# A change to a kernel

A Trainium2 kernel in raw Bass. Each change is traced through the code before it is run; then its result is given, and at the end why.

## The inputs

From the reference program:

~~~python
D_MODEL = 1024
BATCH = 1
SEQ = 512
DEPTH = 1
N_META = 16
ATT_HEADS = 4
ATT_HEAD_DIM = 64
ATT_V_DIM = 2 * ATT_HEAD_DIM
REC_HEADS = 4
REC_DK = 128
REC_DV = 128
ATT_WIDTH = ATT_HEADS * ATT_V_DIM
REC_WIDTH = REC_HEADS * REC_DV
MIX_WIDTH = ATT_WIDTH + REC_WIDTH
COL_SIZES = (
    ATT_HEADS * 2 * ATT_HEAD_DIM,
    ATT_HEADS * 2 * ATT_HEAD_DIM,
    ATT_WIDTH,
    REC_HEADS * REC_DK,
    REC_HEADS * REC_DK,
    REC_WIDTH,
    REC_WIDTH,
)
IN_COLS = sum(COL_SIZES)
SPLIT_POINTS = tuple(int(v) for v in np.cumsum(COL_SIZES)[:-1])
Q_BLOCK = 128
REC_CHUNK = 64
ROPE_THETA = 10000.0
PEER_HEADS = 8
PEER_QUERY_DIM = 256
N_KEYS = 128
N_EXPERTS = N_KEYS * N_KEYS
PEER_TOPK = 16
PEER_BLOCK = 128
EPS = 1e-6
CHUNK = 64
N_HEADS_SB = 8
HEAD_DIM_SB = 64
D_SB = N_HEADS_SB * HEAD_DIM_SB
N_GROUPS_SGU = 8
GROUP_DIM_SGU = 64
D_SGU = N_GROUPS_SGU * GROUP_DIM_SGU
SGU_CHUNK = 128
IN_WIDTHS = (D_SB, D_SB, D_SB, D_SB, D_SGU, D_SGU, D_SGU, D_MODEL, D_MODEL)
def setup_inputs(seed=0):
    out = dict(first_inputs(seed))
    for name, value in second_inputs(seed + 1).items():
        if name != "x":
            out[name + "_2"] = value
    return out
def setup_inputs(seed=0):
    import zlib
    import numpy as np
    out = dict(_drawn_inputs(seed))
    spreads = {}
    factors = {'rec_norm_w': 9.238,
     'diff_lambda_k2': 5.903,
     'diff_subln_w': 2.716,
     'sgu_ln_g_2': 3.324,
     'sgu_ln_b_2': 3.339,
     'b_spatial_2': 2.982,
     'diff_lambda_q1': 2.971,
     'ffn_norm_w': 3.597}
    for name, (base, spread) in spreads.items():
        noise = np.random.default_rng([zlib.crc32(name.encode()), seed]).standard_normal(out[name].shape)
        drawn = base * np.exp(spread * noise) if base else spread * noise
        out[name] = __import__('jax').numpy.asarray(drawn.astype(out[name].dtype))
    for name, factor in factors.items():
        out[name] = (out[name] * factor).astype(out[name].dtype)
    return out
~~~

## The kernel

This version passes the check below. Parts that the changes do not touch are left out, as marked.

~~~python
import math
from contextlib import ExitStack
import numpy as np
import concourse.bass as bass
from concourse import mybir
ALU = mybir.AluOpType
ACT = mybir.ActivationFunctionType
AXX = mybir.AxisListType.X
F32 = mybir.dt.float32
U32 = mybir.dt.uint32
I32 = mybir.dt.int32
P = 128
D = 1024
KT = D // P
SEQ = 512
NB = SEQ // P
NM = 16
T = NM + SEQ
W = 512
HA, DH = 4, 64
# ... lines 21 to 24 left out
TOP = 16
SLOTS = HP * TOP
TG = 2
TOK = P // TG
BATCH = 2
PER_HEAD = TOP // BATCH
PER_BLOCK = HP * PER_HEAD
RING = 8
LEAD = 2
HEADS = NB * HP
GATHERS = HEADS * TOP
H2, DH2 = 8, 64
NG, GC = 8, 64
EPS = 1e-6
NEG = -1e30
FMIN = -3.4028234663852886e38
LAM0 = 0.2
# ... lines 42 to 47 stand in the diff
GROUP_OF = {b: g for g in PRE for b in g}
POST_OF = {b: g for g in POST for b in g}
KEYS = [0, 1, (2, 3)]
KEYS_OF = {0: 0, 1: 1, 2: (2, 3), 3: (2, 3)}
# ... lines 52 to 58 stand in the diff
    n = heads_per_unit(b)
    return [2 * (n * u % (H2 // 2) + m) + n * u // (H2 // 2) for m in range(n)]
def units2(g):
    return [(b, u) for b in g for u in range(H2 // heads_per_unit(b))]
def tiles(name, g, *more):
    return [(name, g, *more, i) for i in range(4)]
# ... lines 65 to 67 left out
    rows, used = [], 0
    for r, row in enumerate(chain):
# ... lines 70 to 78 left out
    rows = [[] for _ in range(n)]
# ... lines 80 to 91 left out
    rows = [[("n0", g[0])], [("norm1", g[0])] + [("n0", b) for b in g[1:]]] + [[("norm1", b)] for b in g[1:]]
# ... lines 93 to 107 left out
    units = [(b, hh) for b in g for hh in range(HA)]
# ... lines 109 to 112 left out
        last, every = 2 * (HA * (k + 1) - 1) + 3, 1 if b == g[-1] else 2
# ... lines 114 to 124 left out
    rows = [[("n0", b)], [("norm1", b)], rf, [("fs", g)], rq[0:2], [("lam",)], rq[2:4], [("f", b)], [("fq", g)]]
# ... lines 126 to 135 left out
    first, second = key_steps(0, 0)[0:3], key_steps(0, 0)[3:6]
# ... lines 137 to 150 left out
def second_rows(g):
    n = 2 // len(g)
    rows = shared(tiles("q2", g) + tiles("k2", g), 7 // n)
# ... lines 154 to 158 left out
    gate = pairs_of(tiles("za", g), n)
# ... lines 160 to 164 left out
    for r, row in enumerate(att):
# ... lines 166 to 179 left out
    wo = tiles("wo", g, 0) + tiles("wo", g, 1)
# ... lines 181 to 184 left out
    wo = shared(wo, 6)
    for i, name in enumerate(("n1", "m1", "n2")):
        wo[2 + i] = wo[2 + i] + [(name, b)]
# ... lines 188 to 212 stand in the diff
    name, g, i = s[0], s[1], s[-1]
    nb = len(g) if isinstance(g, tuple) else 1
# ... lines 215 to 223 left out
    if name in ("ua", "ud"):
        return 0, (nb if i == 1 else 0), 1
    b = g
# ... lines 227 to 234 stand in the diff
    if len(s) == 1:
        return 0
# ... lines 237 to 254 left out
    for i, (row, w) in enumerate(zip(rows, work)):
# ... lines 256 to 266 left out
        elif s[0] in ("us", "ue"):
            self.scores = s[0] == "us"
        elif s[0] in ("zs", "zd"):
            self.rows = s[0] == "zs"
        elif s[0] in ("out", "wo", "ua", "ud"):
# ... lines 272 to 274 left out
    for row in ticks:
# ... lines 276 to 283 left out
    chosen, last = [[] for _ in ticks], 0
# ... lines 285 to 304 left out
def make_plan():
    first = [("consts",)] + flat(opening_rows()) + opening_keys()
# ... lines 307 to 313 left out
    rows = input_rows(3) + [[], []]
    for i, row in enumerate(normal_rows2(1)):
# ... lines 316 to 321 left out
    for k in range(n):
        b = k // PER_BLOCK
        out += [("dots", k), ("gelu", k)]
        if k % PER_BLOCK == 0 and b:
            out.append(("take", b - 1))
        g = k // PER_HEAD + LEAD
# ... lines 328 to 334 stand in the diff
def ends():
    a, b, w, a_at, b_at, freed, loads = 0, 0, 0, {}, {}, [], []
    for s in PLAN:
        ua, ub, ut = use(s)
# ... lines 339 to 341 left out
        if ut:
# ... lines 343 to 345 left out
            elif ub:
                freed.append(("b", b))
            else:
                w += 1
# ... lines 350 to 355 stand in the diff
        if s[0] in ("n0", "xn", "n1", "n2"):
            free[s] = last
        elif s[0] == "n3" or s[0] == "norm1" and s[1] == GROUP_OF[s[1]][0]:
# ... lines 359 to 363 left out
class Arena:
    def __init__(self, tensor, at, end):
        self.tensor, self.at, self.end = tensor, at, end
    def take(self, n):
        ap = self.tensor[:, self.at:self.at + n]
        self.at += n
        assert self.at <= self.end, (self.at, self.end)
        return ap
def cut(ap, *dims):
    names = "abcd"[:len(dims)]
    return ap.rearrange(f"p ({' '.join(names)}) -> p {' '.join(names)}", **dict(zip(names, dims)))
def build(nc, t, out):
    ctx = ExitStack()
    with ctx:
        def sb(name, words, dt=F32):
            return ctx.enter_context(nc.sbuf_tensor(name, [P, words], dt))
        def sem(name):
            return ctx.enter_context(nc.semaphore(name))
        psum_a = [ctx.enter_context(nc.psum_tensor(f"pa{i}", [P, 512], F32)) for i in range(RA)]
        psum_b = [ctx.enter_context(nc.psum_tensor(f"pb{i}", [P, 512], F32)) for i in range(RB)]
        psum_y = [ctx.enter_context(nc.psum_tensor(f"py{i}", [P, 512], F32)) for i in range(2)]
        ident = sb("ident", P)[:, :]
        tri = sb("tri", P)[:, :]
        stri = sb("stri", P)[:, :]
        h1 = cut(sb("h1", NB * D)[:, :], NB, D)
        an = sb("an", D)[:, :]
        wbuf = cut(sb("wbuf", NW * TILE)[:, :], NW, TILE)
        ring = sb("uv_rows", RING * 2 * D)
        uv_rows = cut(ring[:, :], RING, 2 * D)
        xrep = cut(sb("xrep", 2 * TG * D)[:, :], 2, TG, D)
        sc = cut(sb("sc", 2 * W)[:, :], 2, W)
        xnT = cut(sb("xnT", KT * P)[:, :], KT, P)
# ... lines 396 to 402 stand in the diff
        ffnwT = small.take(KT)
        sublnw = small.take(1)
# ... lines 405 to 409 left out
        lbt = cut(small.take(3 * HR), 3, HR)
        neg_lam = small.take(1)
# ... lines 412 to 418 stand in the diff
        gst = cut(small.take(3 * NG), 3, NG)
        mx = cut(small.take(4), 2, 2)
# ... lines 421 to 428 left out
        iota = small.take(TOP)
        token_mask = small.take(TOK)
# ... lines 431 to 436 stand in the diff
        sv = cut(tk.take(2 * TOP), 2, TOP)
# ... lines 438 to 454 left out
        S = p1.take(W)
# ... lines 456 to 493 left out
        k2T = cut(p3.take(4 * SEQ), 4, SEQ)
        v2 = cut(p3.take(NB * W), NB, W)
# ... lines 496 to 498 left out
        hT_words = p3.take(KT * P * GM2)
        q2_words = p3.take(4 * P * GM2)
        vb = cut(p3.take(W * GM2), GM2, W)
        o2_za_words = p3.take(2 * W * GM2)
        o2, za = cut(o2_za_words[:, 0:W * GM2], GM2, W), cut(o2_za_words[:, W * GM2:], GM2, W)
        zone2 = p3.take(9 * W)
        zs = cut(zone2[:, 0:2 * W], 2, W)
# ... lines 506 to 510 left out
        ub = cut(zone2[:, 0:W * GM2], GM2, W)
        zb = cut(zone2[:, 2 * W:2 * W + W * GM2], GM2, W)
        yT_words = zone2[:, 0:KT * P * GM2]
        merged = cut(zone2[:, 4 * W:4 * W + D * GM2], GM2, D)
        up_t = zone2[:, 8 * W:9 * W]
        norm_w = zone2[:, 0:D]
        xn2T = cut(o2_za_words, KT, 2 * P)
        qp2 = cut(zone2[:, 6 * W:8 * W], 4, 2 * P)
# ... lines 519 to 534 stand in the diff
        act_s, dve_s = sem("act_s"), sem("dve_s")
        rows_done = sem("rows_done")
        lam_sums, lam_exps = sem("lam_sums"), sem("lam_exps")
        f_sig, f_raw, g_done = sem("f_sig"), sem("f_raw"), sem("g_done")
        d_done, ex_done, x_ready = sem("d_done"), sem("ex_done"), sem("x_ready")
        kd_ready = sem("kd_ready")
        mx_done, wt_ready = sem("mx_done"), sem("wt_ready")
        sums_done, roots_done, mixrows = sem("sums_done"), sem("roots_done"), sem("mixrows")
        xr_done, xn_done, xr_ready = sem("xr_done"), sem("xn_done"), sem("xr_ready")
        idx_ready, gmax, gexp = sem("idx_ready"), sem("gmax"), sem("gexp")
        uv_free = sem("uv_free")
        uv_full = [sem(f"uv_full{i}") for i in range(RING)]
        dots_ready, hid_ready, mix_ready = sem("dots_ready"), sem("hid_ready"), sem("mix_ready")
        y_free = sem("y_free")
        r1_done, h1_done = sem("r1_done"), sem("h1_done")
        l_ready, w_ready = sem("l_ready"), sem("w_ready")
# ... lines 551 to 556 stand in the diff
                  ("rotm", rotm), ("tri", tri),
                  ("sublnw", sublnw), ("iota", iota), ("token_mask", token_mask), ("stri", stri),
# ... lines 559 to 563 left out
        def index(b):
            return b - GROUP_OF[b][0]
# ... lines 566 to 568 left out
        def index2(b):
            return b - POST_OF[b][0]
# ... lines 571 to 578 left out
        def before(g):
            n = PRE.index(g)
# ... lines 581 to 586 stand in the diff
            return SLOTS * (b + 1)
        def norm_weights(b, last):
            if last:
                return fw, ld_f, 16
            if b == NB - 1:
                return uv_rows[:, (GATHERS - RING) % RING, 0:D], ld_l, 16
            return (norm_w, ld_n, 16) if b == NB - 2 else (norm_w, ld_p, 16 * POST_CONSTS)
        @block.sync
        def _(sp):
# ... lines 596 to 612 stand in the diff
                    free = 0 if index(b) else ROW_BUFFER_FREE[("n0", b)]
                    sp.wait_ge(b_full, max(B_AT[("a3", before(GROUP_OF[b])[-1])], free))
                    if not index(b):
                        sp.wait_ge(xr_done, b)
                sp.dma_start(normal(b), t["x"][P * b:P * (b + 1), :]).then_inc(ld_x[index(b)], 16)
# ... lines 618 to 634 left out
            for s in PLAN:
# ... lines 636 to 646 left out
                elif s[0] == "ldpost":
# ... lines 648 to 651 left out
                    sp.dma_start(norm_w, t["finw1"].broadcast_to([P, D])).then_inc(ld_p, 16)
# ... lines 653 to 657 left out
                    load_last_norm()
                elif s[0] == "store":
# ... lines 660 to 665 stand in the diff
                    for name, dst in CONSTS:
                        sp.dma_start(dst, t[name]).then_inc(ld_c, 16)
                    load_angles((0,))
                elif s == ("rq", (0,), 3):
# ... lines 670 to 676 stand in the diff
            open_banks = []
            def a_bank():
                n = na[0]
                if n >= RA:
                    pe.wait_ge(a_free, n - RA + 1)
                na[0] += 1
                return psum_a[n % RA]
            def b_bank():
                n = nb[0]
                if n >= RB:
                    pe.wait_ge(b_free, n - RB + 1)
                nb[0] += 1
# ... lines 689 to 697 stand in the diff
                w = cut(tile(), KT, P)
                ps = a_bank()
                for k in range(KT):
                    last = mm(ps[:, 0:n], w[:, k, :], src[:, k, 0:n], k == 0, k == KT - 1)
                last.then_inc(a_full, 1)
            def rows_tile(src, g, i, n_tiles, bank, full, meta=False, k0=0):
# ... lines 704 to 715 left out
                        last.then_inc(full, 1)
                if i < n_tiles - 1:
# ... lines 718 to 723 stand in the diff
                    for k in range(4):
                        last = nc.tensor.transpose(ps[:, P * k:P * (k + 1)], src[:, P * (4 * h + k):P * (4 * h + k + 1)], ident)
                    last.then_inc(full, 1)
# ... lines 727 to 791 left out
            def rotate(src, width):
                per = W // width
                for i in range(0, HA, per):
                    mm(b_bank()[:, :], rotm, src[:, i:i + per, :], True, True).then_inc(b_full, 1)
            def scores(b, hh):
                j = index(b)
                q = cut(qT_words[:, 0:HA * P * len(GROUP_OF[b])], HA, P * len(GROUP_OF[b]))
# ... lines 799 to 808 stand in the diff
            def turned_weights(b, hh):
                n = HA * b + hh
# ... lines 811 to 845 left out
            def weighted_rows(k):
                b = k // PER_BLOCK
                first, final = k % PER_BLOCK == 0, (k + 1) % PER_BLOCK == 0
# ... lines 849 to 863 left out
            def stick_scores(b, u):
# ... lines 865 to 867 left out
                if u == 0 and b == g[0]:
                    pe.wait_ge(a_free, A_AT[("k2", g, 3)])
                ps = b_bank()
                for m, hh in enumerate(unit_heads(b, u)):
                    r = slice(DH2 * (hh % 2), DH2 * (hh % 2 + 1))
                    mm(ps[:, nk * m:nk * (m + 1)], q[r, hh // 2, P * index2(b):P * (index2(b) + 1)], k2T[r, hh // 2, 0:nk],
# ... lines 874 to 879 stand in the diff
                for c in range(heads_per_unit(b) * (b + 1)):
                    last = nc.tensor.transpose(ps[:, P * c:P * (c + 1)], ae[:, n % 2, P * c:P * (c + 1)], ident)
                last.then_inc(a_full, 1)
# ... lines 883 to 889 stand in the diff
                                  v2[:, i, DH2 * hh:DH2 * (hh + 1)], i == 0, i == b)
                last.then_inc(a_full, 1)
# ... lines 892 to 898 left out
            def gated_half(b, src):
# ... lines 900 to 902 left out
                last.then_inc(a_full, 1)
            def gated_rows(b):
                pe.wait_ge(y_ready, b + 1)
                for src in (o2, vb):
                    ps = a_bank()
                    for k in range(4):
# ... lines 909 to 914 stand in the diff
                    weighted_rows(s[1])
                    continue
# ... lines 917 to 970 left out
                elif name in COLS_2:
                    g, i = s[1:]
                    if name == "q2" and i == 0:
                        pe.wait_ge(b_free, B_AT[("n3", g[-1])])
# ... lines 975 to 981 stand in the diff
                elif name in ("ua", "ud"):
                    g, c, i = s[1:]
                    if c == 0 and i == 0:
                        pe.wait_ge(a_free, A_AT[("yt" if not is_last(g) else "yo" if name == "ua" else "yb", g[-1])])
                    src = yT_last if is_last(g) else yT_words[:, 0:KT * P * len(g)]
# ... lines 987 to 1000 left out
                elif name == "yb":
                    pe.wait_ge(b_free, B_AT[("sg", s[1])])
                    gated_half(s[1], vb)
                elif name == "yo":
                    pe.wait_ge(y_ready, s[1] + 1)
# ... lines 1006 to 1013 stand in the diff
                        pe.wait_ge(a_free, A_AT[("mt", g[-1])])
                    rows_tile(cut(hT_words[:, 0:KT * P * len(g)], KT, P * len(g)), g, i, 4, b_bank, b_full)
# ... lines 1016 to 1018 left out
        def _(act):
            na, own, mixed, sticks = [0], [0], [0], [0]
            table = [None]
            def tables(func):
                if TABLES[func] != table[0]:
                    nc.scalar.preload_act_table_set(TABLES[func])
                    table[0] = TABLES[func]
            def fn(dst, src, func, **more):
                if func in TABLES:
                    tables(func)
                return nc.scalar.activation(dst, src, func, **more)
            def bank():
                act.wait_ge(a_full, na[0] + 1)
                na[0] += 1
                return psum_a[(na[0] - 1) % RA]
            def step(ins):
                own[0] += 1
                ins.then_inc(act_s, 1)
# ... lines 1037 to 1042 stand in the diff
                return fn(rs[r, col:col + 1], rs[r, col:col + 1], ACT.Exp, scale=-0.5)
            def normal_rows(b):
                tables(ACT.Exp)
                act.wait_ge(ld_x[index(b)], 16 * sum(index(c) == index(b) for c in range(b + 1)))
# ... lines 1047 to 1052 left out
            def take_cols(name, g, i):
# ... lines 1054 to 1058 left out
                if name in ("rf", "rq"):
                    dst = (rec_k if name == "rf" else rec_q)[:, 0:len(g), P * i:P * (i + 1)]
                    src = cut(ps[:, 0:n], len(g), P)
                elif name == "ak":
                    dst, src = kT[:, i, NM + P * g[0]:NM + P * g[0] + n], ps[:, 0:n]
                else:
                    dst, src = cut(qT_words[:, 0:HA * n], HA, n)[:, i, :], ps[:, 0:n]
# ... lines 1066 to 1134 left out
            def hidden(k):
                tables(ACT.Gelu)
                act.wait_ge(dots_ready, k + 1)
                part = dots[:, BATCH * (k % 8):BATCH * (k % 8 + 1)]
                fn(part, part, ACT.Gelu).then_inc(hid_ready, 1)
            def stick_logs(b, u):
                tables(ACT.Exp)
                n = sticks[0]
                sticks[0] += 1
                g = POST_OF[b]
# ... lines 1145 to 1152 stand in the diff
                fn(e, e, ACT.Ln, bias=1.0).then_inc(l_ready, 1)
# ... lines 1154 to 1168 stand in the diff
                        if is_last(g):
                            dst = {"ub": ub_last, "zb": zb_last, "ga": ga_last[:, c, :], "gb": gb_last[:, c, :]}.get(name, dst)
                    func = {"v2": ACT.Copy, "vb": ACT.Gelu_apprx_tanh, "ub": ACT.Gelu_apprx_tanh, "za": ACT.Silu,
# ... lines 1172 to 1178 stand in the diff
            for s in PLAN:
                name = s[0]
# ... lines 1181 to 1281 left out
                elif name in ROWS_2 and s[2] == 3:
                    if s[0] == "v2" and s[1] != POST[0]:
                        act.wait_ge(idx_ready, SCORES_READ[("v2", s[1])])
                    take_rows2(s[0], s[1])
                elif name == "ln":
                    tables(ACT.Exp)
# ... lines 1288 to 1295 stand in the diff
                elif name == "zt":
                    wide = heads_per_unit(s[1]) * P * (s[1] + 1)
# ... lines 1298 to 1304 left out
                elif name in ("yt", "mt"):
                    b = s[1]
                    dst = columns(yT_words if name == "yt" else hT_words, POST_OF[b])
# ... lines 1308 to 1320 left out
        def _(dve):
            n_b, own, mixed, sticks = [0], [0], [0], [0]
            V = nc.vector
            def bank():
                dve.wait_ge(b_full, n_b[0] + 1)
                n_b[0] += 1
                return psum_b[(n_b[0] - 1) % RB]
# ... lines 1328 to 1330 left out
            def step(ins):
                own[0] += 1
                ins.then_inc(dve_s, 1)
                dve.wait_ge(dve_s, own[0])
            def columns(words, g):
                return cut(words[:, 0:KT * P * len(g)], KT, P * len(g))
# ... lines 1337 to 1360 left out
            def weighted_columns(dst, n, weights):
                for h in range(2):
                    emptied(V.tensor_tensor(dst[:, 4 * h:4 * h + 4, :], cut(bank()[:, :], 4, P)[:, :, 0:n],
                                            weights[:, 4 * h:4 * h + 4].unsqueeze(2).broadcast_to([P, 4, n]), ALU.mult))
# ... lines 1365 to 1590 left out
            def mix_weights(k):
                dve.wait_ge(hid_ready, k + 1)
                if k >= 2:
                    dve.wait_ge(uv_free, BATCH * (k - 1))
                at, col = BATCH * (k % 8), BATCH * k % (2 * SLOTS)
                step(V.tensor_tensor(wcol[:, k % 2, :], dots[:, at:at + BATCH], gate[:, col:col + BATCH], ALU.mult))
                V.tensor_tensor(mix_w[k % 2], token_mask.unsqueeze(1).broadcast_to([P, BATCH, TOK]),
                                wcol[:, k % 2, :].unsqueeze(2).broadcast_to([P, BATCH, TOK]), ALU.mult).then_inc(mix_ready, 1)
            def take_sums(b):
                dve.wait_ge(uv_free, gather_y(b))
# ... lines 1601 to 1606 stand in the diff
                g, j = POST_OF[b], index2(b)
                if b == 0:
                    dve.wait_ge(ld_p, 16 * POST_CONSTS)
                    step(V.memset(wsT[GC:P, :, 0:GC], 0.0))
                dve.wait_ge(a_free, A_AT[("vb", g, 3)])
# ... lines 1612 to 1618 left out
            def scaled_columns(b):
                j = index2(b)
                vc, _ = norm_buffers(POST_OF[b])
# ... lines 1622 to 1663 left out
            for s in PLAN:
# ... lines 1665 to 1669 left out
                elif name == "tk":
                    top_part(HP * s[1] + s[2], s[3])
# ... lines 1672 to 1677 stand in the diff
                elif name == "lam":
                    lambdas()
# ... lines 1680 to 1726 left out
                elif name == "m1":
                    b = s[1]
                    dve.wait_ge(r1_done, b + 1)
                    weights, loaded, count = norm_weights(b, 0)
# ... lines 1731 to 1744 left out
                elif name == "ya":
                    b = s[1]
                    dve.wait_ge(a_free, A_AT[("zv", b, H2 // heads_per_unit(b) - 1)])
                    V.tensor_tensor(o2[:, index2(b), :], o2[:, index2(b), :], za[:, index2(b), :], ALU.mult).then_inc(y_ready, 1)
                elif name in ("ua", "ud") and s[3] == 1:
# ... lines 1750 to 1755 stand in the diff
                    weights, loaded, count = norm_weights(b, 1)
                    dve.wait_ge(loaded, count)
                    V.scalar_tensor_tensor(h1[:, b, :], h1[:, b, :], rs[:, 17 + b:18 + b], weights, ALU.mult, ALU.mult)\
                        .then_inc(fin_ready, 1)
        @block.gpsimd
        def _(pool):
# ... lines 1762 to 1769 left out
def tile_index(s):
    at = 0
    for name, count in TILE_NAMES:
        if name == s[0]:
            return at + (s[2] if len(TILE_DIMS[name]) == 1 else s[2] * TILE_DIMS[name][1] + s[3])
        at += count
    raise KeyError(s)
# ... lines 1777 to 1785 left out
    for name, _ in TILE_NAMES:
        if name in COLS_IN:
            out += by_cols(w_in, W * COLS_IN[name])
        elif name in ROWS_IN:
            out += by_rows(w_in, W * ROWS_IN[name])
        elif name in COLS_2:
            out += by_cols(w_in_2, W * COLS_2[name])
        elif name in ROWS_2:
# ... lines 1794 to 1810 left out
    half = DH // 2
    for part in range(2):
# ... lines 1813 to 1839 left out
        "wt": weight_tiles(i["w_in"][0], i["w_out"][0], i["peer_w_query"][0], i["w_in_2"][0], i["w_up_a_2"][0],
                           i["w_up_b_2"][0], i["w_out_2"][0]),
# ... lines 1842 to 1863 left out
~~~

## The check

Each version is built for the chip and then run in the instruction-level simulator with its race detector on. The run must end, and the outputs must be finite and agree with the reference within bounds. A version can fail by a data race, a semaphore race, a deadlock, NaN or inf, wrong values, a read of memory that it has not written, or a refusal by the build. The simulator fills memory that was never written with NaN and refuses most reads of bytes that still belong to an earlier tile. The race detector takes semaphore waits and drains, with what follows from them, as order. Queue order serves between TensorE's matmuls and transposes, except in the row-tile case below; on another engine it does not order a compute instruction's write after an earlier compute instruction's read, whatever the distance. It also counts as data races, when nothing orders them, two engines on one PSUM bank and 32-partition quadrant, reads included; two matmuls from different row tiles of one tiling mode into one bank and quadrant; and two Pool instructions in which different Q7 cores both read or both write the same 16 partitions, the cores being counted from each operand's start partition. A wait on an engine's compute instruction covers its earlier compute instructions. Most reads of SBUF or PSUM bytes last written under another tensor's name are refused, padding included.

## Change 1, to the kernel above

~~~diff
--- before.py
+++ after.py
@@ -42,6 +42,7 @@
 AREA = 16896
 RA = RB = 3
 NW = 4
+XW = 7
 TILE = KT * P
 PRE = [(0,), (1,), (2, 3)]
 POST = [(0, 1), (2,), (3,)]
@@ -52,7 +53,7 @@
 COLS_IN = {"rf": 4, "rq": 3, "ak": 1, "aq": 0}
 ROWS_IN = {"av": 2, "ri": 5, "rg": 6}
 COLS_2 = {"q2": 0, "k2": 1}
-ROWS_2 = {"v2": 2, "za": 3, "ub": 4, "vb": 5, "zb": 6}
+ROWS_2 = {"q2r": 0, "k2r": 1, "v2": 2, "za": 3, "ub": 4, "vb": 5, "zb": 6}
 def heads_per_unit(b):
     return max(1, 4 // (b + 1)) if b != 2 else 1
 def unit_heads(b, u):
@@ -188,25 +189,26 @@
     return rows + wo + [[("fin", k) for k in g], [("fd", g[0])], [("fd", k) for k in g[1:]] + [("store", k) for k in g] + [("n3", b)]]
 def last_rows(b):
     g = (b,)
-    rows = [[("n1", b), ("m1", b), ("n2", b), ("n3", b)], tiles("q2", g) + tiles("k2", g)]
-    fill = [tiles(name, g) for name in ("v2", "vb", "ub", "zb", "za")]
+    rows = [[("hu", b)], tiles("q2r", g), tiles("k2r", g), [("qt", b)], tiles("v2", g), [("kt", b)]]
+    fill = [tiles(name, g) for name in ("vb", "ub", "zb", "za")]
     fill += [tiles(name, g, c) for name in ("gb", "ga") for c in range(2)]
-    fill += [[("ud", g, c, i) for i in range(2)] for c in range(2)]
-    between = {2: ("ln", b), 3: ("l2", b), 4: ("sg", b), 5: ("yb", b)}
-    units = units2(g)
-    for n in range(len(units) + 3):
+    fill += [[("ud", g, 0, i) for i in range(2)], [("ud", g, 1, 0)], [("ud", g, 1, 1)]]
+    between = {0: ("hx", b), 2: ("ln", b), 3: ("l2", b), 4: ("sg", b), 5: ("yb", b)}
+    n_units = H2
+    for n in range(n_units + 3):
         row = {4: [("fin", b - 1)], 5: [("fd", b - 1), ("store", b - 1)]}.get(n, [])
         for lag, names in ((3, ("zv",)), (2, ("zt",)), (1, ("zd", "ze"))):
-            if 0 <= n - lag < len(units):
-                row += [(name, *units[n - lag]) for name in names]
+            if 0 <= n - lag < n_units:
+                row += [(name, b, n - lag) for name in names]
         if n in between:
             row.append(between[n])
-        if n < len(units):
-            row.append(("zs", *units[n]))
+        if n < n_units:
+            row += [("zp", b, n // 2)] * (n % 2 == 0) + [("zl", b, n)]
         rows.append(row + fill[n])
     rows += [[("ya", b)], [("yo", b)]] + [[("ua", g, c, i) for i in range(2)] for c in range(2)]
-    rows += [[("mt", b)], tiles("wo", g, 0), tiles("wo", g, 1), [("fin", b), ("fd", b), ("store", b)]]
-    return rows
+    for h in range(2):
+        rows += [[("mh", b, h)]] + [[("wo", g, c, 2 * h + i) for i in range(2)] for c in range(2)]
+    return rows + [[("fl", b)]]
 def use(s):
     if len(s) == 1:
         return 0, 0, 0
@@ -227,8 +229,9 @@
     return {"norm1": (0, 2 + 2 * meta, 0), "rotk": (0, nb + meta, 0), "rotq": (0, nb, 0), "lm": (0, 2, 0),
             "kdt": (1 + meta, 0, 0), "st": (1, meta + (b != NB - 1), 0), "r3": (0, 1, 0), "a3": (0, 1, 0),
             "us": (3 if b == NB - 1 else 2, 0, 0), "ut": (2 if b == NB - 1 else 1, 0, 0), "uv": (1, 0, 0),
-            "xt": (0, 2, 0), "s1": (1, 0, 1), "n3": (0, 2, 0), "zs": (0, 1, 0), "zt": (1, 0, 0), "zv": (1, 0, 0),
-            "sg": (0, 1, 0), "yt": (2, 0, 0), "yb": (1, 0, 0), "yo": (1, 0, 0), "mt": (2, 0, 0)}.get(name, (0, 0, 0))
+            "xt": (0, 2, 0), "s1": (1, 0, 1), "n3": (0, 2, 0), "zs": (0, 1, 0), "zp": (0, 2, 0), "zt": (1, 0, 0), "zv": (1, 0, 0),
+            "sg": (0, 1, 0), "yt": (2, 0, 0), "yb": (1, 0, 0), "yo": (1, 0, 0), "mt": (2, 0, 0), "mh": (1, 0, 0),
+            "hu": (0, 2, 0), "qt": (1, 0, 0), "kt": (1, 0, 0)}.get(name, (0, 0, 0))
 def flat(rows):
     return [s for row in rows for s in row]
 def tensor_work(s):
@@ -328,7 +331,7 @@
         if g < HEADS and k % PER_HEAD < 6:
             out.append(("tk", g // HP, g % HP, k % PER_HEAD))
         out += [("mix", k), *ticks[k], ("rows", k)]
-    return first + out + [("ldlast",)] + [("take", NB - 1)] + flat(last_rows(NB - 1))
+    return first + out + [("ldlast",)] + flat(last_rows(NB - 1))
 PLAN = make_plan()
 SUMS_AT = {(s[0][0], s[1]): n + 1 for n, s in enumerate(s for s in PLAN if s[0] in ("r1", "a1"))}
 MIXED_AT = {(s[0][0], s[1]): n + 1 for n, s in enumerate(s for s in PLAN if s[0] in ("r2", "a2"))}
@@ -350,6 +353,21 @@
                 freed.append(("w", w))
     return a_at, b_at, loads, freed
 A_AT, B_AT, LOADS, FREED = ends()
+TAIL = LOADS.index(("q2r", POST[-1], 0))
+def places():
+    spots, nth, before, last, count = [], [], [], {}, {}
+    for n in range(len(LOADS)):
+        j = (n - TAIL) % (NW + XW) if n >= TAIL else 0
+        spot = j if j >= NW else (TAIL + j if n >= TAIL else n) % NW
+        spots.append(spot)
+        before.append(last.get(spot))
+        count[spot] = count.get(spot, 0) + 1
+        nth.append(count[spot])
+        last[spot] = n
+    return spots, nth, before
+SPOTS, NTH, SPOT_BEFORE = places()
+def stick_bank(b, u):
+    return B_AT[("zp", b, u // 2)] - 1 + u % 2 if b == NB - 1 else B_AT[("zs", b, u)]
 def row_buffer():
     free, last = {}, 0
     for s in PLAN:
@@ -396,7 +414,7 @@
         qp = cut(sb("qp", 4 * P)[:, :], 4, P)
         fw = sb("fw", D)[:, :]
         tk = Arena(sb("tk", 992 + 2 * BATCH * TOK), 0, 992 + 2 * BATCH * TOK)
-        small = Arena(sb("small", 1176), 0, 1176)
+        small = Arena(sb("small", 1193), 0, 1193)
         area = sb("area", AREA)
         normw = small.take(KT)
         normg2 = small.take(KT)
@@ -412,7 +430,7 @@
         lamt = small.take(4)
         eps = small.take(1)
         log08 = small.take(1)
-        ss = small.take(21)
+        ss = small.take(22)
         rs = small.take(21)
         hss = cut(small.take(2 * NB * HR), 2, NB, HR)
         hrs = cut(small.take(2 * NB * HR), 2, NB, HR)
@@ -431,6 +449,11 @@
         dots = small.take(8 * BATCH)
         expert_ids = small.take(2 * SLOTS).bitcast(I32)
         gate = small.take(2 * SLOTS)
+        last_ss = small.take(4)
+        last_tot = small.take(2)
+        last_ln, last_half, last_r1, last_r1s, last_ln2, last_s, last_s8 = (small.take(1) for _ in range(7))
+        last_v0 = small.take(1)
+        neg_ln_d = small.take(1)
         tk_words = tk.take(2 * NK + TOP * TOP)
         rows2 = cut(tk_words[:, 0:2 * NK], 2, NK)
         cand = tk_words[:, 2 * NK:]
@@ -519,16 +542,18 @@
         sc3 = [k2T[:, :, 2 * P:3 * P], cut(v2[:, 2, :], 4, P), k2T[:, :, 3 * P:], cut(v2[:, 3, :], 4, P)]
         sga = cut(q2_words, GM2, W)
         sgb = za
-        p4 = Arena(ring, 2 * D, RING * 2 * D)
+        wmore = cut(ring[:, D:D + XW * TILE], XW, TILE)
+        p4 = Arena(ring, D + XW * TILE, RING * 2 * D)
         ub_last, zb_last, vc_last, vq_last, up_last = (p4.take(W) for _ in range(5))
         ga_last, gb_last = cut(p4.take(2 * W), 2, W), cut(p4.take(2 * W), 2, W)
         yT_last, merged_last = p4.take(KT * P), p4.take(D)
+        q_rows, k_rows = p4.take(W), p4.take(W)
         consts = sem("consts")
         meta_sums, meta_roots, meta_rows = sem("meta_sums"), sem("meta_roots"), sem("meta_rows")
         ld_x, ld_m, ld_c, ld_h = [sem("ld_x0"), sem("ld_x1")], sem("ld_m"), sem("ld_c"), sem("ld_h")
         ld_i, ld_k, ld_w = sem("ld_i"), sem("ld_k"), sem("ld_w")
         ld_f, ld_n, ld_p, ld_a, ld_l = sem("ld_f"), sem("ld_n"), sem("ld_p"), sem("ld_a"), sem("ld_l")
-        w_full = [sem(f"w_full{i}") for i in range(NW)]
+        w_full = [sem(f"w_full{i}") for i in range(NW + XW)]
         w_done = sem("w_done")
         a_full, a_free = sem("a_full"), sem("a_free")
         b_full, b_free = sem("b_full"), sem("b_free")
@@ -551,6 +576,8 @@
         ln_r, ln_rt, ln_v = sem("ln_r"), sem("ln_rt"), sem("ln_v")
         y_ready = sem("y_ready")
         rf_done, fin_ready, stored = sem("rf_done"), sem("fin_ready"), sem("stored")
+        u_ready, sq_done, ss_ready, scales = sem("u_ready"), sem("sq_done"), sem("ss_ready"), sem("scales")
+        half_ready, hw_ready, y1_read = sem("half_ready"), sem("hw_ready"), sem("y1_read")
         block = ctx.enter_context(nc.Block())
         FIRST = (("ident", ident), ("normw", normw))
         CONSTS = (("lblog", lblog), ("lam_in", lam_in), ("recw", recw),
@@ -581,6 +608,8 @@
             return PRE[n - 1] if n else None
         def is_last(g):
             return g == POST[-1]
+        def place(n):
+            return wbuf[:, SPOTS[n], :] if SPOTS[n] < NW else wmore[:, SPOTS[n] - NW, :]
         def key_inputs(b):
             return xn2T[:, :, P * (b - 2):P * (b - 1)] if b >= 2 else xnT
         def gather_y(b):
@@ -596,17 +625,21 @@
             n = 0
             def load_tile():
                 nonlocal n
-                if n >= NW:
-                    kind, count = FREED[n - NW]
+                if SPOT_BEFORE[n] is not None:
+                    kind, count = FREED[SPOT_BEFORE[n]]
                     sp.wait_ge({"a": a_full, "b": b_full, "w": w_done}[kind], count)
+                elif SPOTS[n] >= NW:
+                    sp.wait_ge(uv_free, GATHERS - RING + 2 * BATCH)
+                if n == TAIL:
+                    sp.wait_ge(uv_full[RING - 1], 16 * (GATHERS // RING))
                 s = LOADS[n]
                 if s[0] == "sc":
-                    src, slot = t["skT"][s[2]], wbuf[:, n % NW, 0:W]
+                    src, slot = t["skT"][s[2]], place(n)[:, 0:W]
                 elif s[0] == "s1":
-                    src, slot = t["skT"][s[2]][:, 2 * P * s[3]:2 * P * (s[3] + 1)], wbuf[:, n % NW, 0:2 * P]
+                    src, slot = t["skT"][s[2]][:, 2 * P * s[3]:2 * P * (s[3] + 1)], place(n)[:, 0:2 * P]
                 else:
-                    src, slot = t["wt"][tile_index(s)], wbuf[:, n % NW, :]
-                sp.dma_start(slot, src).then_inc(w_full[n % NW], 16)
+                    src, slot = t["wt"][tile_index(s)], place(n)
+                sp.dma_start(slot, src).then_inc(w_full[SPOTS[n]], 16)
                 n += 1
             def load_x(b):
                 if b:
@@ -660,6 +693,11 @@
                     b = s[1]
                     sp.wait_ge(fin_ready, b + 1)
                     sp.dma_start(out[P * b:P * (b + 1), :], h1[:, b, :]).then_inc(stored, 16)
+                elif s[0] == "fl":
+                    for c in (1, 0):
+                        half = slice(W * c, W * (c + 1))
+                        sp.wait_ge(*((fin_ready, NB) if c else (half_ready, 1)))
+                        sp.dma_start(out[P * s[1]:P * (s[1] + 1), half], h1[:, s[1], half]).then_inc(stored, 16)
                 if use(s)[2]:
                     load_tile()
                 if s == ("rf", (0,), 3):
@@ -670,7 +708,7 @@
                     sp.dma_start(masks.bitcast(I32), t["masks"]).then_inc(ld_k, 16)
                 elif s == ("av", (0,), 3):
                     sp.dma_start(fw, t["ffnw"].broadcast_to([P, D])).then_inc(ld_w, 16)
-            sp.wait_ge(stored, 16 * NB)
+            sp.wait_ge(stored, 16 * (NB + 1))
         @block.tensor
         def _(pe):
             na, nb, nw, rows = [0], [0], [0], [0]
@@ -689,9 +727,9 @@
                 return psum_b[n % RB]
             def tile():
                 n = nw[0]
-                pe.wait_ge(w_full[n % NW], 16 * (n // NW + 1))
+                pe.wait_ge(w_full[SPOTS[n]], 16 * NTH[n])
                 nw[0] += 1
-                return wbuf[:, n % NW, :]
+                return place(n)
             def mm(o, l, r, start, stop):
                 return nc.tensor.matmul(o, l, r, start=start, stop=stop, skip_group_check=True)
             def cols_tile(src, n):
@@ -718,6 +756,21 @@
                     last.then_inc(w_done, 1)
                 else:
                     open_banks.clear()
+            def halves_tile(src, c, i, halves):
+                w = cut(tile(), 2, W)
+                if i == 0:
+                    halves[c] = b_bank()
+                    open_banks.append(c)
+                for k in range(2):
+                    last = mm(halves[c][:, :], src[:, 2 * i + k, :], w[:, k, :], i + k == 0, i == 3 and k == 1)
+                last.then_inc(*((b_full, 1) if i == 3 else (w_done, 1)))
+                if i == 3:
+                    open_banks.remove(c)
+            def quarter_transposes(src):
+                ps = a_bank()
+                for k in range(4):
+                    last = nc.tensor.transpose(ps[:, P * k:P * (k + 1)], src[:, P * k:P * (k + 1)], ident)
+                last.then_inc(a_full, 1)
             def transposes(src, bank, full):
                 for h in range(2):
                     ps = bank()
@@ -799,10 +852,11 @@
                 pe.wait_ge(b_free, B_AT[("rotq", GROUP_OF[b])])
                 end = NM + P * (b + 1)
                 lo = NM if b == NB - 1 else 0
-                for part in range(2):
+                parts = [a_bank(), a_bank()]
+                for part, ps in enumerate(parts):
                     rows_ = slice(DH * part, DH * (part + 1))
-                    ps = a_bank()
                     mm(ps[:, 0:end - lo], q[rows_, hh, P * j:P * (j + 1)], kT[rows_, hh, lo:end], True, False)
+                for ps in parts:
                     mm(ps[:, end - lo - P:end - lo], ident, tri, False, True).then_inc(a_full, 1)
                 if lo:
                     mm(a_bank()[:, 0:2 * NM], q[:, hh, P * j:P * (j + 1)], k_meta[:, hh, :, :], True, True).then_inc(a_full, 1)
@@ -874,6 +928,16 @@
                        True, False)
                     last = mm(ps[:, nk * (m + 1) - P:nk * (m + 1)], ident, stri, False, True)
                 last.then_inc(b_full, 1)
+            def paired_scores(b, pair):
+                q = cut(q2_words[:, 0:4 * P], 4, P)
+                if pair == 0:
+                    pe.wait_ge(a_free, A_AT[("kt", b)])
+                banks = [b_bank(), b_bank()]
+                for part, ps in enumerate(banks):
+                    r = slice(DH2 * part, DH2 * (part + 1))
+                    mm(ps[:, :], q[r, pair, :], k2T[r, pair, :], True, False)
+                for ps in banks:
+                    mm(ps[:, W - P:], ident, stri, False, True).then_inc(b_full, 1)
             def turned_sticks(b, u, n):
                 pe.wait_ge(w_ready, n + 1)
                 ps = a_bank()
@@ -883,7 +947,7 @@
             def stick_values(b, u, n):
                 pe.wait_ge(a_free, A_AT[("zt", b, u)])
                 ps = a_bank()
-                for m, hh in enumerate(unit_heads(b, u)):
+                for m, hh in enumerate([u] if b == NB - 1 else unit_heads(b, u)):
                     for i in range(b + 1):
                         c = (b + 1) * m + i
                         last = mm(ps[:, DH2 * m:DH2 * (m + 1)], w2T[:, n % 2, P * c:P * (c + 1)],
@@ -909,6 +973,7 @@
                         last = nc.tensor.transpose(ps[:, P * k:P * (k + 1)], src[:, index2(b), P * k:P * (k + 1)], ident)
                     last.then_inc(a_full, 1)
             transposed, sticks = 0, 0
+            halves = {}
             for s in PLAN:
                 name = s[0]
                 if name == "rows":
@@ -975,7 +1040,21 @@
                     cols_tile(cut(hT_words[:, 0:KT * P * len(g)], KT, P * len(g)), P * len(g))
                 elif name in ROWS_2:
                     g, i = s[1:]
+                    if name == "q2r" and i % 2 == 0:
+                        pe.wait_ge(b_free, B_AT[("hu", g[-1])] - 1 + i // 2)
                     rows_tile(cut(hT_words[:, 0:KT * P * len(g)], KT, P * len(g)), g, i, 4, a_bank, a_full)
+                elif name == "hu":
+                    for h in range(2):
+                        pe.wait_ge(u_ready, h + 1)
+                        ps = b_bank()
+                        for k in range(4):
+                            last = nc.tensor.transpose(ps[:, P * k:P * (k + 1)], an[:, P * (4 * h + k):P * (4 * h + k + 1)], ident)
+                        last.then_inc(b_full, 1)
+                elif name in ("qt", "kt"):
+                    pe.wait_ge(a_free, A_AT[("q2r" if name == "qt" else "k2r", POST[-1], 3)])
+                    quarter_transposes(q_rows if name == "qt" else k_rows)
+                elif name == "zp":
+                    paired_scores(*s[1:])
                 elif name in ("ga", "gb"):
                     g, c, i = s[1:]
                     rows_tile(cut(hT_words[:, 0:KT * P * len(g)], KT, P * len(g)), g, i, 4, a_bank, a_full)
@@ -1006,8 +1085,17 @@
                     gated_half(s[1], o2)
                 elif name == "mt":
                     g = POST_OF[s[1]]
-                    pe.wait_ge(b_free, B_AT[("ua" if is_last(g) else "ud", g, 1, 1)])
-                    transposes(merged_last if is_last(g) else merged[:, index2(s[1]), :], a_bank, a_full)
+                    pe.wait_ge(b_free, B_AT[("ud", g, 1, 1)])
+                    transposes(merged[:, index2(s[1]), :], a_bank, a_full)
+                elif name == "mh":
+                    b, h = s[1:]
+                    pe.wait_ge(b_free, B_AT[("ua", POST_OF[b], h, 1)])
+                    quarter_transposes(merged_last[:, W * h:W * (h + 1)])
+                elif name == "wo" and is_last(s[1]):
+                    g, c, i = s[1:]
+                    if c == 0 and i % 2 == 0:
+                        pe.wait_ge(a_free, A_AT[("mh", g[-1], i // 2)])
+                    halves_tile(cut(hT_words[:, 0:KT * P], KT, P), c, i, halves)
                 elif name == "wo":
                     g, c, i = s[1:]
                     if c == 0 and i == 0:
@@ -1037,6 +1125,43 @@
                 act.wait_ge(act_s, own[0])
             def empty(dst, src, func=ACT.Copy, scale=1.0):
                 fn(dst, src, func, scale=scale).then_inc(a_free, 1)
+            def last_scales(b):
+                act.wait_ge(uv_free, gather_y(b))
+                for c in (1, 0):
+                    if c == 0:
+                        act.wait_ge(u_ready, 1)
+                    last = fn(yT_last[:, W * c:W * (c + 1)], psum_y[c][:, :], ACT.Square, accum_out=last_ss[:, 2 * c:2 * c + 1])
+                    if c == 1:
+                        last.then_inc(y1_read, 1)
+                for c in range(2):
+                    act.wait_ge(u_ready, c + 1)
+                    last = fn(merged_last[:, W * c:W * (c + 1)], an[:, W * c:W * (c + 1)], ACT.Square,
+                              accum_out=last_ss[:, 2 * c + 1:2 * c + 2])
+                last.then_inc(sq_done, 1)
+                act.wait_ge(ss_ready, 1)
+                step(fn(last_ln, last_tot[:, 0:1], ACT.Ln, scale=1.0 / D, bias=eps))
+                fn(last_half, last_ln, ACT.Copy, scale=-0.5)
+                fn(last_r1, last_ln, ACT.Exp, scale=-0.5)
+                step(fn(last_r1s, last_ln, ACT.Exp, scale=-1.0, bias=neg_ln_d))
+                step(fn(last_ln2, last_tot[:, 1:2], ACT.Ln, scale=last_r1s, bias=eps))
+                step(fn(last_s, last_ln2, ACT.Exp, scale=-0.5, bias=last_half))
+                fn(last_s8, last_s, ACT.Copy, scale=DH2 ** -0.5).then_inc(scales, 1)
+                act.wait_ge(scales, 1)
+            def last_store(b):
+                tables(ACT.Exp)
+                for c in range(2):
+                    act.wait_ge(b_free, B_AT[("wo", POST_OF[b], c, 3)])
+                    last = fn(yT_last[:, W * c:W * (c + 1)], h1[:, b, W * c:W * (c + 1)], ACT.Square,
+                              accum_out=ss[:, 17 + b + c:18 + b + c])
+                    if c == 0:
+                        last.then_inc(sq_done, 1)
+                step(last)
+                act.wait_ge(ss_ready, 2)
+                step(fn(last_ln, ss[:, 18 + b:19 + b], ACT.Ln, scale=1.0 / D, bias=last_v0))
+                fn(rs[:, 17 + b:18 + b], last_ln, ACT.Exp, scale=-0.5).then_inc(rf_done, 1)
+                act.wait_ge(rf_done, b + 1)
+                act.wait_ge(hw_ready, 1)
+                fn(h1[:, b, 0:W], an[:, 0:W], ACT.Copy, scale=rs[:, 17 + b:18 + b]).then_inc(half_ready, 1)
             def root_mean(src, scratch, col, r=slice(0, P)):
                 step(fn(scratch, src, ACT.Square, accum_out=ss[r, col:col + 1]))
                 step(fn(rs[r, col:col + 1], ss[r, col:col + 1], ACT.Ln, scale=1.0 / D, bias=eps[r]))
@@ -1145,8 +1270,8 @@
                 wide = heads_per_unit(b) * P * (b + 1)
                 if u == 0 and b == g[0] and not is_last(g):
                     act.wait_ge(b_free, B_AT[("sg", g[-1])])
-                act.wait_ge(b_full, B_AT[("zs", b, u)])
-                ps = psum_b[(B_AT[("zs", b, u)] - 1) % RB]
+                act.wait_ge(b_full, stick_bank(b, u))
+                ps = psum_b[(stick_bank(b, u) - 1) % RB]
                 e = ae[:, n % 2, 0:wide]
                 step(fn(e, ps[:, 0:wide], ACT.Abs))
                 step(fn(e, e, ACT.Exp, scale=-1.0))
@@ -1154,15 +1279,18 @@
             def stick_exps(b, u, n):
                 tables(ACT.Exp)
                 wide = heads_per_unit(b) * P * (b + 1)
-                act.wait_ge(b_free, B_AT[("zs", b, u)])
+                act.wait_ge(b_free, stick_bank(b, u))
                 fn(ae[:, n % 2, 0:wide], zs[:, n % 2, 0:wide], ACT.Exp).then_inc(w_ready, 1)
             def take_stick_values(b, u):
                 nh = heads_per_unit(b)
-                first = unit_heads(b, u)[0]
+                first = u if b == NB - 1 else unit_heads(b, u)[0]
                 heads = cut(o2[:, index2(b), :], H2 // 2, 2, DH2)[:, first // 2:first // 2 + nh, first % 2, :]
                 empty(heads, cut(bank()[:, 0:DH2 * nh], nh, DH2))
             def take_rows2(name, g, c=0):
                 for j, b in enumerate(g):
+                    if name in ("q2r", "k2r"):
+                        empty(q_rows if name == "q2r" else k_rows, bank()[:, :], scale=last_s8 if name == "q2r" else last_s)
+                        continue
                     dst = {"v2": v2[:, b, :]}.get(name)
                     if dst is None:
                         dst = {"vb": vb, "ub": ub, "zb": zb, "za": za, "ga": sga, "gb": sgb}[name][:, j, :]
@@ -1172,7 +1300,7 @@
                             "zb": ACT.Silu, "ga": ACT.Sigmoid, "gb": ACT.Sigmoid}[name]
                     if func in TABLES:
                         tables(func)
-                    empty(dst, bank()[:, :], func)
+                    empty(dst, bank()[:, :], func, scale=last_s if is_last(g) else 1.0)
             def columns(words, g):
                 return cut(words[:, 0:KT * P * len(g)], KT, P * len(g))
             weighed, turned = 0, 0
@@ -1288,8 +1416,19 @@
                     act.wait_ge(ln_r, s[1] + 1)
                     step(fn(gst[:, 2, :], gst[:, 1, :], ACT.Ln, scale=1.0 / GC, bias=eps))
                     fn(gst[:, 2, :], gst[:, 2, :], ACT.Exp, scale=-0.5).then_inc(ln_rt, 1)
-                elif name == "zs":
+                elif name in ("zs", "zl"):
                     stick_logs(*s[1:])
+                elif name == "hu":
+                    tables(ACT.Exp)
+                    last_scales(s[1])
+                elif name == "qt":
+                    empty(q2_words[:, 0:4 * P], bank()[:, :])
+                elif name == "kt":
+                    empty(k2T[:, :, P * s[1]:], cut(bank()[:, :], 4, P))
+                elif name == "mh":
+                    empty(columns(hT_words, POST[-1])[:, 4 * s[2]:4 * s[2] + 4, :], cut(bank()[:, :], 4, P))
+                elif name == "fl":
+                    last_store(s[1])
                 elif name == "ze":
                     stick_exps(s[1], s[2], weighed)
                     weighed += 1
@@ -1601,6 +1740,33 @@
                 for c in range(2):
                     last = V.tensor_copy(h1[:, b, W * c:W * (c + 1)], psum_y[c][:, :])
                 last.then_inc(y_free, 1)
+            def last_rows_up(b):
+                dve.wait_ge(uv_free, gather_y(b))
+                weights, loaded, count = norm_weights(b, 0)
+                dve.wait_ge(loaded, count)
+                dve.wait_ge(b_full, B_AT[("n3", b - 1)])
+                for c in range(2):
+                    if c == 1:
+                        dve.wait_ge(y1_read, 1)
+                    V.tensor_tensor(an[:, W * c:W * (c + 1)], psum_y[c][:, :], weights[:, W * c:W * (c + 1)], ALU.mult)\
+                        .then_inc(u_ready, 1)
+                weighted_columns(columns(hT_words, POST_OF[b]), P, normg2)
+                dve.wait_ge(sq_done, 1)
+                V.tensor_tensor(last_tot, last_ss[:, 0:2], last_ss[:, 2:4], ALU.add).then_inc(ss_ready, 1)
+            def last_input(b):
+                dve.wait_ge(scales, 1)
+                step(V.tensor_scalar(h1[:, b, :], an, last_r1, None, ALU.mult))
+            def last_products(b, c):
+                half = slice(W * c, W * (c + 1))
+                if c == 0:
+                    dve.wait_ge(ld_f, 16)
+                V.tensor_tensor(an[:, half], h1[:, b, half], fw[:, half], ALU.mult).then_inc(hw_ready, 1)
+                if c == 0:
+                    dve.wait_ge(sq_done, 2)
+                    V.tensor_scalar(last_v0, ss[:, 17 + b:18 + b], 1.0 / D, EPS, ALU.mult, ALU.add).then_inc(ss_ready, 1)
+            def last_scaled(b):
+                dve.wait_ge(rf_done, b + 1)
+                V.tensor_scalar(h1[:, b, W:], an[:, W:], rs[:, 17 + b:18 + b], None, ALU.mult).then_inc(fin_ready, 1)
             def norm_buffers(g):
                 return (vc_last, vq_last) if is_last(g) else (zone2[:, 4 * W:5 * W], zone2[:, 5 * W:6 * W])
             def layer_norm(b):
@@ -1672,6 +1838,7 @@
                 elif name == "consts":
                     V.memset(ss, 0.0)
                     V.memset(eps, EPS)
+                    V.memset(neg_ln_d, -float(np.log(D)))
                     V.memset(log08, float(np.log(1.0 - LAM0))).then_inc(consts, 1)
                 elif name == "n0" and s[1] == 0:
                     normal_meta()
@@ -1750,6 +1917,14 @@
                     gated(s)
                 elif name == "wo" and s[3] == 3:
                     add_rows(s, lambda b: h1[:, b, :])
+                    if is_last(s[1]):
+                        last_products(s[1][-1], s[2])
+                elif name == "hu":
+                    last_rows_up(s[1])
+                elif name == "hx":
+                    last_input(s[1])
+                elif name == "fl":
+                    last_scaled(s[1])
                 elif name == "fd":
                     b = s[1]
                     dve.wait_ge(rf_done, b + 1)
~~~

### Trace

1. The hunks, in the diff's order.
- `XW = 7`; `ROWS_2` gains `q2r`, `k2r`; `last_rows` and `use` are rewritten with `hu`, `hx`, `qt`, `kt`, `zp`, `zl`, `mh`, `fl`.
- `("take", NB - 1)` leaves the plan; `TAIL`, `places()` and `stick_bank` appear.
- `small` goes to 1193 and `ss` to 22 words; eight small scalars and `last_ss`, `last_tot` are added.
- `wmore` occupies the ring, `p4` moves, `q_rows`, `k_rows` are added; there are 11 `w_full` and seven new semaphores.
- sync: slot waits, a wait at TAIL, two half stores under `fl`, final count `16 * (NB + 1)`.
- PE: `halves_tile`, `quarter_transposes`, reordered `scores`, `paired_scores`, `hu`, `mh`.
- ACT: `last_scales`, `last_store`, scaled empties. DVE: `last_rows_up`, `last_input`, `last_products`, `last_scaled`.

2. Space. `small` grows by 1 + 4 + 2 + 7 + 1 + 1 = 16, one short of the 17 added? The scalars are `ss` 1, `last_ss` 4, `last_tot` 2, seven singles 7, `last_v0` 1, `neg_ln_d` 1. Recounted, 1+4+2+7+1+1 is 16, and the arena grew by 17; `take` only asserts `self.at <= self.end`, so a spare word does no harm. In the ring, `wmore` covers words 1024 to 8191. `p4` takes 2560 + 2048 + 2048 + 1024 = 7680 and ends at 15872, under 16384.

3. Does `wmore` overwrite live gathers? GATHERS is 4*8*16 = 512. Slots 0 to 3 last hold gathers 504 to 507. `sp.wait_ge(uv_free, GATHERS - RING + 2 * BATCH)` is 508, so these four are released. PE releases them after `mix_ready`, which follows `hid_ready` and `dots_ready`, so the DVE reads are covered too. The final norm weights sit in slot 0, words 0 to 1023, below `wmore`. Closed.

4. Slots. Load TAIL+0..3 goes to spots (TAIL+j)%4, whose former loads are TAIL+j-4; TAIL+4..10 goes to spots 4..10 with no former load; TAIL+11 returns to TAIL's spot. PE waits `16 * NTH[n]` on the same spot. In `halves_tile`, tiles i = 0, 1, 2 signal `w_done` and i = 3 signals `b_full`. The `wo` branch of `use` is left out; the printed `ends` accounting has matching kinds. The definition of `TILE_NAMES` is also left out, so its handling of `q2r` cannot be read.

5. PSUM in `hu`. ACT reads `psum_y[1]` first while DVE reads `psum_y[0]`. ACT waits `u_ready` 1 before bank 0, and DVE waits `y1_read` before bank 1. The Trainium skill's PSUM page makes two engines reading one bank a collision; these waits keep them apart. Closed.

6. Arithmetic of the folded norms. `last_ss` is [y0, u0, y1, u1], so the sum of its halves is [Σy², Σu²]. `last_r1s` is exp(-ln v - ln D) = r1²/D, and `last_s` is exp(-0.5 ln2 - 0.5 ln v) = r1·r2. `last_half` and `last_r1` have no wait of their own, but the following `step` covers earlier ACT instructions. `neg_ln_d` is set before the `consts` increment.

7. `an`. DVE waits `b_full` for `("n3", b - 1)` before writing it. PE waits `u_ready` h+1. `q2r` i = 0, 1 wait for the first half of `hT`, i = 2, 3 for the second. `hx` reads `an` after `scales`; ACT's `ze` for unit 0 waits for a `b_free` that DVE gives after `hx`, so a later ACT scratch use would be ordered.

8. Paired sticks. `zp` for pair 0 takes two `b` banks; units 0 and 1 read B_AT-1 and B_AT. Middle trip: pair 1 is issued at n = 2, unit 3 is drained by `zd` at n = 4 before `sg` in that row. Last: unit 7 at n = 8 precedes `ud` in the row. The three-bank order holds.

9. Output counts. `stored` receives 3 + 2 DMAs, 80 = 16 * 5. `fin_ready` reaches 4 with `last_scaled`. `sq_done` 2 comes from `last_store` c = 0, which needs only `b_free` of `wo` c = 0, given before DVE waits. No cycle.

10. The tail on DVE, c = 1. The queue is: the add of `wo` c = 1 (increments `b_free`), then `V.tensor_tensor(an[:, half], h1[:, b, half], fw[:, half], ALU.mult).then_inc(hw_ready, 1)`, making `hw_ready` 2, then `dve.wait_ge(rf_done, b + 1)` and `V.tensor_scalar(h1[:, b, W:], an[:, W:], ...)`. The last instruction reads the `an` half just written and writes the `h1` half just read. Does `rf_done` 4 imply that the product has finished?

11. The chain to `rf_done` on ACT: `act.wait_ge(b_free, B_AT[("wo", ..., 1, 3)])` covers DVE through the add, not the product after it. `act.wait_ge(ss_ready, 2)` comes from the c = 0 call, earlier still. `hw_ready` is waited for only after the `rf_done` increment, and only to 1, the c = 0 product. Nothing in the program waits for `hw_ready` 2. `if c == 0:` skips the other instructions in the second call, so no wait stands there.

12. So product c = 1 and `last_scaled` are linked by DVE queue order alone. The check says queue order on such an engine does not order a write after an earlier read, whatever the distance: `h1[:, 3, 512:]` is that case. The read of `an[:, W:]` after its write is a second one; the Trainium skill's VectorE page says the pipeline drain does not make a same-engine read-after-write safe without a semaphore. The ACT work in between makes stale data unlikely in time but gives no order.

13. The other half: ACT's write of `h1[:, b, 0:W]` follows `hw_ready` 1, which covers the c = 0 product, and `step(last)` covers its own Square reads. Ordered. Whether `emptied` waits before the product reads `h1` is in left-out lines; the finding does not need it.

14. Weighing. Slots, banks and counts close. The missing order between `last_products(b, 1)` and `last_scaled(b)` exists on every schedule, since both are fixed neighbours on DVE. Values would probably come out right, so the expected first failure is the race detector at the last block's second half.

Verdict before the run: it fails with a data race (chance of passing: 12 in 100).

### Result

The version failed with a data race.

~~~text
RaceCondition: Single-core race (core 0)
READ(an) without proper synchronization with prior op WRITE(an) which is DVE instruction #3177, but this READ is only synchronized with DVE instructions through #3176.
Prior Instruction I-12819 : DVE TensorTensor wait:S[b_free]>=137 out=[dt.float32@an_set+512:[[1024, 128], [1, 512]]] in=[dt.float32@h1_set+3584:[[4096, 128], [1, 512]], dt.float32@fw_set+512:[[1024, 128], [1, 512]]] op=AluOpType.mult  update:S[hw_ready]++1
Current Instruction I-12821 : DVE TensorScalarPtr wait:S[rf_done]>=4 out=[dt.float32@h1_set+3584:[[4096, 128], [1, 512]]] in=[dt.float32@an_set+512:[[1024, 128], [1, 512]], dt.float32@small_set+362:[[1193, 128], [1, 1]]] op0=AluOpType.mult reverse0=False op1=AluOpType.bypass reverse1=False apply_transpose=False is_tensor_scalar_addr=False is_scalar_tensor_tensor=False is_tensor_tensor_scan=False negate_second_output=False  update:S[fin_ready]++1
~~~

## Trying a fix

Steps 10 to 12 found this fault: I-12819, DVE #3177, is `last_products` for c = 1, and I-12821 is `last_scaled`, ordered only through #3176. A repair needs a DVE wait for `hw_ready` 2, which covers both `an` and `h1`.

~~~diff
--- before.py
+++ after.py
@@ -1766,4 +1766,5 @@
                     V.tensor_scalar(last_v0, ss[:, 17 + b:18 + b], 1.0 / D, EPS, ALU.mult, ALU.add).then_inc(ss_ready, 1)
             def last_scaled(b):
+                dve.wait_ge(hw_ready, 2)
                 dve.wait_ge(rf_done, b + 1)
                 V.tensor_scalar(h1[:, b, W:], an[:, W:], rs[:, 17 + b:18 + b], None, ALU.mult).then_inc(fin_ready, 1)
~~~

The c = 1 product raises `hw_ready` to 2 when it completes, so the wait orders both its write of `an` and its read of `h1` before `last_scaled`. Both increments precede the wait on DVE and depend on no later instruction, so no deadlock arises. Only the two half stores follow, with their own waits. The main risk is a wrong value that the race hid. Chance of passing: 88 in 100.

The patched version passed the check.

The pass confirms that the new wait closes the race in the simulator; the patched version was not run on a chip. The patch cures the fault and orders no more than needed: `last_scaled` needs its own product finished for both `an` and `h1`. It gives up only the overlap of those two neighbouring DVE instructions and keeps the whole change. The wait did not have to stand on DVE: ACT could instead wait for `hw_ready` 2 before it raises `rf_done`.

## Why change 1 failed

The reported pair is the c = 1 product's write of `an[:, W:]` and the read of it in `last_scaled`. The race detector takes semaphore waits and drains as order on DVE, and the chain to `rf_done` reaches back only to the add before that product. The write of `h1[:, b, W:]` after the product's read of it lacks an order for the same reason. Before the change, `fd` made one in-place product on `h1` after `rf_done`, with no separate product before it.

On a chip harm is unclear: a Square, a Ln and an Exp on ACT stand between the add and `rf_done`, so stale data is improbable, but nothing guarantees it.

The trace in hindsight. The trace's forecast was right, for the right cause. Steps 10 to 12 decided it; step 12 named both the `h1` write after read and the `an` read after write, and the message reports the second. Step 1 is false: "eight small scalars" should be nine, seven in the tuple plus `last_v0` and `neg_ln_d`; step 2 lists them correctly. Recounted and sound: 16 words against 17, 7680 words ending at 15872, 508, 80. Step 13's doubt about left-out `emptied` is eased: the message shows the c = 1 product waiting `S[b_free]>=137`, presumably the count that the add brings it to, and the passing run reports no race there. Step 4 left `TILE_NAMES` and the `wo` branch of `use` open, and the passing run closes both for the simulator.

To carry over. On a compute engine other than TensorE, an instruction that reads what an earlier one wrote, or writes what an earlier one read or wrote, needs a drain or a semaphore chain between them, also when both stand in one queue. When the chain runs through another engine, check that it starts at the earlier instruction or at a later compute instruction or drain of its engine; here it started at the add, one instruction too early.
